# A change to a kernel

A Trainium2 kernel in raw Bass. Each change is traced through the code before it is run; then its result is given, and at the end why.

## The inputs

From the reference program:

~~~python
D_MODEL = 2048
BATCH = 1
SEQ = 256
DEPTH = 2
HEAD_DIM = 128
MIX_WIDTH = 2048
Q_BLOCK = 128
ROPE_THETA = 10000.0
EPS = 1e-6
MASKED = -1e30
FORCED = 1e9
NSA_HEADS = 8
NSA_KV_GROUPS = 2
NSA_CMP_LEN = 32
NSA_CMP_STRIDE = 16
NSA_CMP_HIDDEN = 256
NSA_SEL_LEN = 64
NSA_SEL_TOPN = 16
NSA_WINDOW = 512
DIFF_HEADS = 4
DIFF_QK_DIM = 64
DIFF_V_DIM = 128
DSA_HEADS = 12
DSA_KV_HEADS = 4
IDX_HEADS = 16
IDX_DIM = 64
DSA_TOPK_MAX = 256
MEM_HEADS = 4
MEM_LEN = 256
EVEN_SPLITS = (
    NSA_HEADS * HEAD_DIM,
    6 * NSA_KV_GROUPS * HEAD_DIM,
    NSA_HEADS * 3,
    NSA_HEADS * HEAD_DIM,
    DIFF_HEADS * 2 * DIFF_QK_DIM,
    DIFF_HEADS * 2 * DIFF_QK_DIM,
    DIFF_HEADS * DIFF_V_DIM,
    DIFF_HEADS * DIFF_V_DIM,
    MEM_HEADS * HEAD_DIM,
    MEM_HEADS * HEAD_DIM,
)
EVEN_IN = sum(EVEN_SPLITS)
ODD_IN = sum(ODD_SPLITS)
DEPTH_2 = 1
POOL_WIDTH = 1024
POOL_WINDOWS = (2, 4, 8, 16)
POOL_GROUPS = len(POOL_WINDOWS)
POOL_GROUP = POOL_WIDTH // POOL_GROUPS
def setup_inputs(seed=0):
    out = dict(first_inputs(seed))
    for name, value in second_inputs(seed + 1).items():
        if name != "x":
            out[name + "_2"] = value
    return out
def setup_inputs(seed=0):
    import zlib
    import numpy as np
    out = dict(_drawn_inputs(seed))
    spreads = {}
    factors = {'norm_gain': 3.049,
     'mem_norm_gain': 8.0,
     'mem_qk_gain': 8.0,
     'nsa_qk_gain': 8.0,
     'diff_qk_gain': 5.539,
     'diff_lambda': 7.103,
     'diff_subln_gain': 6.381,
     'dsa_qk_gain': 8.0,
     'g_mix_2': 4.806,
     'g_cross_2': 8.0,
     'g_mem_2': 8.0,
     'g_ffn_2': 64.0,
     'g_final_2': 7.839}
    for name, (base, spread) in spreads.items():
        noise = np.random.default_rng([zlib.crc32(name.encode()), seed]).standard_normal(out[name].shape)
        drawn = base * np.exp(spread * noise) if base else spread * noise
        out[name] = __import__('jax').numpy.asarray(drawn.astype(out[name].dtype))
    for name, factor in factors.items():
        out[name] = (out[name] * factor).astype(out[name].dtype)
    return out
~~~

## The kernel

This version passes the check below. Parts that the changes do not touch are left out, as marked.

~~~python
import math
from contextlib import ExitStack
import concourse.bass as bass
from concourse import mybir
import numpy as np
F32 = mybir.dt.float32
F32R = mybir.dt.float32r
BF16 = mybir.dt.bfloat16
I32 = mybir.dt.int32
U32 = mybir.dt.uint32
ALU = mybir.AluOpType
ACT = mybir.ActivationFunctionType
AX = mybir.AxisListType.X
P = 128
D = 2048
S = 256
NT = S // P
KC = D // P
DH = 128
# ... lines 20 to 22 left out
RAW = 4
COLS = 512
STEP_GZ, STEP_CI = 352, 368
N_CMP, CMP_STRIDE, CMP_LEN, CMP_HID = 15, 16, 32, 256
E1 = 128
EA_KV, EA_G, EA_Z, EB, EM, EVEN_IN = 1024, 2560, 2584, 3608, 5656, 6680
# ... lines 29 to 70 left out
        self.src, self.shape = src, shape
# ... lines 72 to 75 left out
def build_in(nc, A, out, ctx):
# ... lines 77 to 98 left out
    def W(off, *shape):
        n = int(np.prod(shape))
        assert off + n <= WORK, (off, shape)
        v = work[:, off:off + n]
        if len(shape) == 2:
            v = v.rearrange("p (a b) -> p a b", a=shape[0])
        elif len(shape) == 3:
            v = v.rearrange("p (a b c) -> p a b c", a=shape[0], b=shape[1])
        return v
# ... lines 108 to 111 left out
    evac_act = sem("evac_act")
    evac_dve = sem("evac_dve")
# ... lines 114 to 118 left out
    both = sem("both")
# ... lines 120 to 124 left out
    dve_step = sem("dve_step")
# ... lines 126 to 144 left out
    late_in = sem("late_in")
# ... lines 146 to 187 left out
    class Gemm:
        def __init__(self, w, c0, c1, dst, step=COLS, order=(0, 1, 2, 3)):
            self.step, self.order = step, order
            self.first = len(items) // 4
            self.dst = dst
            self.widths = []
            self.act0, self.dve0 = evacs[-1]
            self.adds = dst is None
            for c in range(c0, c1, step):
                n = min(step, c1 - c)
                self.widths.append(n)
                evacs.append((evacs[-1][0] + (not self.adds), evacs[-1][1] + 1))
                for j in order if c == c0 else range(4):
                    at = 4 * KC // 4 * P * c + j * P * 4 * n
                    items.append(Item(w[at:at + P * 4 * n].rearrange("(p x) -> p x", p=P), (4, n)))
    class OutGemm:
        def __init__(self, w, parts, columns):
            self.first, self.parts = len(items) // 4, parts
            self.act0, self.dve0 = evacs[-1]
            self.steps = [[(j, c, j == part[0], j == part[-1]) for c in cols for j in part]
                          for part, cols in zip(parts, columns)]
            for j, c, _, _ in self.steps[0] + self.steps[1]:
                at = 4 * KC // 4 * P * COLS * c + j * P * 4 * COLS
                items.append(Item(w[at:at + P * 4 * COLS].rearrange("(p x) -> p x", p=P), (4, COLS)))
            evacs.append((evacs[-1][0], evacs[-1][1] + 8))
        def part(self, p):
            return 4 * self.first + p * len(self.steps[0]), 4 * p, self.steps[p]
# ... lines 215 to 221 left out
    BQT, BKT = W(8192, 8, S), W(10240, 4, S)
    A_PROJ = W(11520, NT, 3608)
    AQT, AKT = W(4096, 8, S), W(6144, 4, S)
    RAWT, WINDOWS = W(10240, 4, S), Y[:, :, 0:1024]
# ... lines 226 to 231 stand in the diff
    IQT, IKZ = W(14496, 8, S), W(16544, 2, S)
    def part(name, k):
        return A[f"{name}.{k}"]
    g_memkv = [None, None]
# ... lines 236 to 240 left out
    g_akv = Gemm(part("even_w", EA_KV), 0, EA_G - EA_KV, A_PROJ[:, :, EA_KV:EA_G])
    g_b = Gemm(part("even_w", EB), 0, EM - EB, B_PROJ)
    g_aq = Gemm(part("even_w", 0), 0, EA_KV, A_PROJ[:, :, 0:EA_KV])
# ... lines 244 to 249 left out
    g_gz = Gemm(part("even_w", EA_G), 0, EB - EA_G, A_PROJ[:, :, EA_G:EB], STEP_GZ)
# ... lines 251 to 279 left out
    QTR = 32
# ... lines 281 to 291 left out
    class Turn:
        def __init__(self, blocks, split=False, dve_only=False):
            self.first, self.blocks, self.split = len(turn_counts) - 1, blocks, split
            for b, (_, outs) in enumerate(blocks):
# ... lines 296 to 303 left out
    def head_turn(srcs, dst, scale=None):
# ... lines 305 to 310 left out
    def row_turn(src, gain, quarters=(0, 1, 2, 3), shift=0):
# ... lines 312 to 329 left out
    def heads_of(t, c0, n, dh=DH):
        return [t[:, :, c0 + h * dh:c0 + (h + 1) * dh] for h in range(n)]
    def plain_units(n_heads, qT, kT, vs, dst, mask=None, causal_keys=False, kind="plain", gate=None):
        us = []
        for t in range(NT):
            for h in range(0, n_heads, 2):
                us.append(dict(tile=t, nk=(t + 1) if causal_keys else NT, kind=kind,
# ... lines 337 to 339 left out
                               dst=dst(t, h), gate=None if gate is None else gate(t, h)))
        return us
    G_MEM, G_X0, G_X1, G_MIX, G_MEM2, G_CROSS, G_FFN = range(7)
    plan = {}
# ... lines 344 to 375 left out
    KCN = W(22352, 2, P)
# ... lines 377 to 380 left out
    ROPE_C = W(23952, 256)
# ... lines 382 to 475 left out
    gsm = sb("gsm", [P, 4, P])
# ... lines 477 to 483 left out
    def _(sp):
# ... lines 485 to 487 left out
        for n in range(n_static):
# ... lines 489 to 495 left out
            dst = raw[:, n % RAW, 0:it.size]
            sp.dma_start(dst, it.src).then_inc(landed[n % RAW], 16)
# ... lines 498 to 502 left out
        for n, (what, q) in enumerate(order):
            base, src = n_static + QTR * n, uu if what == "U" else vv
            if (what, q) == ("V", HALVED):
                for k in range(2):
                    with sp.Fori(0, HLOOPS) as i:
                        for s in range(RAW):
                            sp.wait_ge(lo_done, 4 * i + (base + 16 * k + s - RAW + 1))
# ... lines 510 to 513 left out
            with sp.Fori(0, QTR // RAW) as i:
                for s in range(RAW):
                    sp.wait_ge(lo_done, 4 * i + (base + s - RAW + 1))
                    sp.dma_start(raw[:, s], src[bass.ds(4 * i + (q * QTR + s), 1)].rearrange("a p c -> p (a c)")
                                 ).then_inc(landed[s], 16)
        for t in range(NT):
            sp.wait_ge(dve_out, t + 1)
            sp.dma_start(out[0, t * P:(t + 1) * P, 1024:2048], x[:, t, 1024:2048]).then_inc(out_done, 16)
    AT_MK_ROOTS, AT_MK_HEADS, AT_MK_TURN = 2, 3, 5
# ... lines 523 to 530 stand in the diff
    AT_ROPE, AT_TURN, AT_SCORES, AT_SQUARES, AT_C_KEYS, AT_ROOTS, AT_HEADS = 13, 17, 21, 26, 30, 36, 37
    class Steps:
        def __init__(self, eng, s):
            self.eng, self.s, self.n, self.phase = eng, s, 0, 0
            self.sq = 0
# ... lines 536 to 549 left out
        def begin(self, g):
            self.slot, self.base = -1, g if isinstance(g, int) else 4 * g.first
        def until(self, slot):
            while self.slot < slot:
                yield
        def meet_at(self, slot):
            self.arrive()
            yield from self.until(slot)
            self.wait_all()
        def pair_at(self, slot):
            self.pairs += 1
            self.eng.drain().then_inc(both, 1)
            yield from self.until(slot)
            self.eng.wait_ge(both, 2 * self.pairs)
        def pair(self):
            self.pairs += 1
            self.eng.drain().then_inc(both, 1)
            self.eng.wait_ge(both, 2 * self.pairs)
        def hand(self):
            self.eng.drain().then_inc(handed, 1)
        def take(self):
            self.hands += 1
            self.eng.wait_ge(handed, self.hands)
        def side(self, program, n):
            if program is not None:
                self.slot = n - self.base
                next(program, None)
        def rest(self, program):
            self.slot = 10 ** 6
            for _ in program:
                pass
    @block.tensor
    def _(pe):
        st = Steps(pe, None)
        turns = {}
        def turn_pair(name):
            if name not in turns:
                turns[name] = [turn_steps(plan[name]), 0]
            steps, pair = turns[name]
            if name == "mem0":
                pe.wait_ge(mem_half, 32)
                if pair >= 2:
# ... lines 592 to 600 left out
            if name in ("x1", "x2"):
                pe.wait_ge(evac_dve, g_out[name == "x2"].dve0 + 4 + pair + 1)
            if name == "x3":
                pe.wait_ge(evac_dve, g_out2.dve0 + 8)
            next(steps)
            turns[name][1] += 1
        def gemm(g, side=None, turned=None, turning=None):
# ... lines 608 to 632 left out
            def emptied(i):
                if not isinstance(i, int) or g.dve0 + i - 1 > 0:
                    if not g.adds:
                        pe.wait_ge(evac_act, i + (g.act0 - 1))
                    pe.wait_ge(evac_dve, i + (g.dve0 - 1))
# ... lines 638 to 653 left out
        def out_part(g, p, rows=None, ahead=0, turning=None, side=None):
            first, sum0, steps = g.part(p)
# ... lines 656 to 658 left out
            for m, (j, c, begins, ends) in enumerate(steps):
                n = first + m
                if begins:
                    pe.wait_ge(evac_act, g.act0 - (n_sum == 0))
                    pe.wait_ge(evac_dve, g.dve0 + n_sum - 1)
# ... lines 664 to 686 left out
        def turn_steps(T):
            for b, (srcs, outs) in enumerate(T.blocks):
                n = T.first + b
                if n >= 4:
                    a, d = turn_counts[n - 3]
                    if a:
                        pe.wait_ge(turn_act, a)
                    if d:
                        pe.wait_ge(turn_dve, d)
                for i, s in enumerate(srcs):
                    rows, w = s.shape[0], s.shape[-1]
                    mm = pe.transpose(ps[0:w, 4 + n % 4, i * P:i * P + rows], s, ident[0:rows, 0:rows])
                mm.then_inc(turn_ready, 1)
                if b % 2 == 1:
                    yield
# ... lines 702 to 769 left out
        def cross_side():
            yield
            pe.wait_ge(evac_act, g_xk.act0 + 1)
            pe.wait_ge(evac_dve, g_xk.dve0 + 1)
            yield from turn_steps(plan["xk"])
        def memory_side(l):
            yield from st.until(AT_MEM_TURN + 1)
            st.take()
# ... lines 778 to 783 left out
        def qk_phases():
            for _ in range(3):
                st.meet()
        def cmp_gemm(side):
            for j in range(2):
                pe.wait_ge(evac_act, cmp_act0 - 1 + j)
                pe.wait_ge(evac_dve, cmp_dve0 - 1 + j)
# ... lines 791 to 805 left out
        def first_side():
            yield from memory_side(0)
            yield from st.until(AT_RAW)
            pe.wait_ge(evac_act, g_akv.act0 + 1)
            pe.wait_ge(evac_dve, g_akv.dve0 + 1)
# ... lines 811 to 813 left out
            st.take()
# ... lines 815 to 819 left out
            yield from st.until(AT_CH)
            attended(plan["ab"])
            pe.wait_ge(evac_act, cmp_act0 + 2)
            yield from turn_steps(plan["cht"])
            turned(plan["cht"])
            for j in range(2):
                for g in range(2):
                    for c in range(2):
                        mm = pe.matmul(ps[0:N_CMP, 7, (2 * j + g) * P:(2 * j + g + 1) * P],
                                       CHT[:, j, c, g * 16:g * 16 + N_CMP], W2[:, j, c], start=(c == 0), stop=(c == 1),
                                       skip_group_check=True)
            mm.then_inc(cmp_ready, 1)
            yield from st.until(AT_ROWS)
            st.take()
            yield from st.until(AT_KCT)
# ... lines 835 to 841 stand in the diff
            if r == 0:
                for t in range(NT):
                    for h in range(8):
                        mm = pe.matmul(ps[:, 2, t * P + h * 16:t * P + h * 16 + N_CMP], AQT[:, h, t * P:(t + 1) * P],
                                       KCT[:, h // 4, 0:N_CMP], start=(t + h == 0), stop=True, skip_group_check=True)
# ... lines 847 to 885 left out
        def index_side():
            yield from memory_side(1)
            yield from st.until(AT_TURN + 1)
            st.take()
# ... lines 890 to 905 left out
        for _ in range(3):
# ... lines 907 to 923 left out
        pe.wait_ge(evac_dve, g_out[0].dve0 + 4)
        for r, _ in enumerate(attend_steps(plan["as"])):
# ... lines 926 to 958 left out
        out_part(g_out2, 1, rows="y2", ahead=2, turning=("mem2", (3, 5, 6)))
# ... lines 960 to 972 left out
        for j in range(4):
            n = 4 * co_first + j
            pe.wait_ge(lo_done, n + 1)
            for t in range(NT):
                o = ps[:, 2 * (j % 2) + t, :]
                if j >= 2 and t == 0:
                    pe.wait_ge(evac_dve, co_dve0 + j - 1)
# ... lines 980 to 990 left out
        pe.wait_ge(evac_dve, co_dve0 + 4)
        scaled_pair(0)
        scaled_pair(1)
        def key_scores(g):
            if g == 0:
                turned(plan["sk"])
            pe.wait_ge(evac_act, pq_act0 + g + 1)
            pe.wait_ge(evac_dve, pq_dve0 + g + 1)
# ... lines 999 to 1007 left out
        for g in range(4):
            if g >= 2:
                pe.wait_ge(evac_act, pq_act0 + g - 1)
                pe.wait_ge(evac_dve, pq_dve0 + g - 1)
# ... lines 1012 to 1146 left out
    SS, RR, NEG, RSUM, RINV, LAMC, M8 = 0, 64, 132, 140, 148, 156, 168
    ANG_R, ANG_CS = W(18528, NT, 2, 16), W(19648 + 32, NT, 2, 16)
    def sm(a, n=1):
        return small[:, a:a + n]
    def hv(ap, h):
        return ap.rearrange("p (h d) -> p h d", h=h)
    def head_jobs(t, c0, n, dh, g, scale=1.0, rope=True, step=None):
        step = step or n
        return [(t[:, tile, c0 + h * dh:c0 + (h + step) * dh], step, dh, g, scale, rope, tile)
                for h in range(0, n, step) for tile in range(NT)]
    SCALE = DH ** -0.5
    J_mk = head_jobs(MKV, 0, 4, DH, 1, 1.0, False) + head_jobs(MKV1, 0, 4, DH, 2, 1.0, False)
    J_mq = head_jobs(M_PROJ, 0, 4, DH, 3, SCALE, False)
# ... lines 1160 to 1166 stand in the diff
    ROPE64 = W(23440, NT, 128)
    ROPE_IN = W(14496, NT, 256)
    ROPE64_IN = W(21632, NT, 128)
    @block.scalar
    def _(act):
        st = Steps(act, act_step)
# ... lines 1173 to 1175 left out
        def load(dst, src):
            act.dma_start(dst, src).then_inc(late_in, 16)
            late[0] += 16
        def loaded():
            act.wait_ge(late_in, late[0])
# ... lines 1181 to 1198 left out
        def turn_pair(name):
            if name not in turns:
                turns[name] = turn_steps(plan[name])
            next(turns[name])
        def gemm(g, side=None, turned=None, turning=None, rows=None):
            def evac(i):
# ... lines 1205 to 1208 left out
                dst = g.dst[1 + i][:, 0, 0:w] if isinstance(g.dst, tuple) else g.dst[:, 0, i * g.step:i * g.step + w]
                act.wait_ge(norm_r, norms[0])
                act.activation(dst, ps[:, 2 * par, 0:w], ACT.Copy, scale=sm(NR)).then_inc(evac_act, 1)
            for i in range(len(g.widths)):
                for j in range(4):
# ... lines 1214 to 1216 left out
                    if rows is not None:
# ... lines 1218 to 1225 left out
        def out_part(g, p, rows=None, fore=0, turning=None, side=None):
            first, sum0, steps = g.part(p)
            for _ in range(fore):
# ... lines 1229 to 1239 left out
        def norm_part(rows, slot, short):
# ... lines 1241 to 1244 left out
            if slot == (2 if short else 4):
                act.wait_ge(norm_var, norms[0])
                act.activation(sm(NSD, 2), sm(NSUM, 2), ACT.Sqrt).then_inc(norm_sd, 1)
# ... lines 1248 to 1250 left out
        def turn_steps(T):
            for b, (srcs, outs) in enumerate(T.blocks):
                n = T.first + b
                if T.split:
                    act.wait_ge(turn_ready, n + 1)
                    for hi, lo, (c0, c1), gain in outs:
                        act.activation(hi, ps[:, 4 + n % 4, c0:c1], ACT.Copy,
                                       scale=1.0 if gain is None else gain).then_inc(turn_act, 1)
                elif n % 2 == 0:
                    act.wait_ge(turn_ready, n + 1)
                    for dst, (r0, r1), (c0, c1), scale in outs:
                        src = ps[r0:r1, 4 + n % 4, c0:c1]
                        if len(dst.shape) == 3:
                            src = src.rearrange("p (a b) -> p a b", a=dst.shape[1])
                        act.activation(dst, src, ACT.Copy, scale=scale or 1.0).then_inc(turn_act, 1)
                if b % 2 == 1:
                    yield
# ... lines 1268 to 1296 left out
        def squares(jobs, sq=SQ):
            for j, (src, n, dh, *_, where) in enumerate(jobs):
                if sqs[0]:
                    act.wait_ge(sq_free, sqs[0])
                rows = src.shape[0]
                dst = W(sq, n * dh)[0:rows]
                if len(src.shape) == 3:
                    dst = hv(dst, n)
                act.activation(dst, src, ACT.Square).then_inc(sq_ready, 1)
                sqs[0] += 1
                if j % 2 == 1:
                    yield
        def qk(jobs, tables=(), mid=None, end=None):
# ... lines 1310 to 1315 left out
            tot = sum(j[1] for j in jobs)
# ... lines 1317 to 1329 left out
        def keys_side():
            act.wait_ge(evac_dve, g_memkv[1].dve0 + 2)
# ... lines 1332 to 1334 left out
            tot = sum(j[1] for j in J_mk)
# ... lines 1336 to 1344 left out
        def memory_side(l):
            loaded()
            act.wait_ge(evac_dve, g_m[l].dve0 + 2)
            yield from squares(J_mq)
            yield from st.pair_at(AT_MEM_ROOTS)
            tot = sum(j[1] for j in J_mq)
            act.activation(sm(SS, tot), sm(SS, tot), ACT.Sqrt)
            if l == 0:
# ... lines 1353 to 1358 left out
                load(ROPE_A, A["rope128"])
                load(PET, A["pe_t"])
                load(W2, A["cmp_w2"])
                load(ROPE_C, A["rope_cmp"])
# ... lines 1363 to 1365 left out
            loaded()
# ... lines 1367 to 1377 left out
        def first_side():
# ... lines 1379 to 1382 left out
            loaded()
            yield from st.until(AT_K - 1)
            yield from st.pair_at(AT_K)
            act.wait_ge(evac_dve, g_akv.dve0 + 3)
            yield from squares(J_ak)
            yield from st.until(AT_K_ROOTS - 1)
            yield from st.pair_at(AT_K_ROOTS)
            tot = sum(j[1] for j in J_ak)
            act.activation(sm(SS, tot), sm(SS, tot), ACT.Sqrt)
            yield from st.pair_at(AT_K_HEADS)
            yield from st.until(AT_B_SQUARES)
            act.wait_ge(evac_dve, g_b.dve0 + 2)
            yield from squares(J_b)
            yield from st.until(AT_B_ROOTS - 1)
            yield from st.pair_at(AT_B_ROOTS)
            tot = sum(j[1] for j in J_b)
            act.activation(sm(SS, tot), sm(SS, tot), ACT.Sqrt)
# ... lines 1400 to 1408 left out
            yield from turn_steps(plan["bq"])
            yield from turn_steps(plan["bk"])
            yield from st.until(AT_B)
            steps = attend_steps(plan["ab"])
# ... lines 1413 to 1422 stand in the diff
            yield from turn_steps(plan["cht"])
            yield from st.until(AT_SUB - 1)
            yield from st.pair_at(AT_SUB)
            yield from squares(J_sub)
            yield from st.until(AT_SUB_ROOTS - 1)
            yield from st.pair_at(AT_SUB_ROOTS)
            tot = sum(j[1] for j in J_sub)
            act.activation(sm(SS, tot), sm(SS, tot), ACT.Sqrt)
            silu(B_PROJ[:, :, 1536:2048])
# ... lines 1432 to 1442 stand in the diff
                                  ).then_inc(vbd_in, 16)
# ... lines 1444 to 1456 stand in the diff
                act.activation(PC, PC, ACT.Exp).then_inc(comp_exp, 1)
            if r == 6:
                act.wait_ge(comp_mm, 2)
                act.activation(PCT, ps[:, 3, 0:2 * P].rearrange("p (t k) -> p t k", t=NT), ACT.Copy
# ... lines 1461 to 1468 left out
        def pool_side():
            yield from st.until(AT_ANGLES - 1)
            loaded()
# ... lines 1472 to 1482 left out
            loaded()
# ... lines 1484 to 1486 left out
        def index_side():
            yield from memory_side(1)
            yield from st.until(AT_ROPE - 1)
            loaded()
# ... lines 1491 to 1497 left out
            for v in range(16):
# ... lines 1499 to 1502 left out
                if v % 2 == 1 and st.slot == AT_SQUARES - 1:
                    yield from st.pair_at(AT_SQUARES)
                    act.wait_ge(evac_act, g_c.act0 + 3)
                    act.wait_ge(evac_dve, g_c.dve0 + 3)
                    sums = squares(J_c, SQ_C)
                elif v % 2 == 1:
                    if st.slot in (AT_SQUARES, AT_SQUARES + 1):
                        next(sums)
                    yield
            yield from st.until(AT_C_KEYS)
            load(ROPE_IN, A["rope128"])
            act.wait_ge(evac_act, g_c.act0 + 4)
            act.wait_ge(evac_dve, g_c.dve0 + 4)
            yield from sums
            loaded()
            yield from st.until(AT_ROOTS - 1)
            yield from st.pair_at(AT_ROOTS)
            tot = sum(j[1] for j in J_c)
# ... lines 1521 to 1523 left out
            act.wait_ge(evac_dve, g_cz.dve0 + 3)
# ... lines 1525 to 1551 left out
        def hidden(j):
            act.wait_ge(item_used, 4 * cmp_first + 4 * j + 4)
            act.activation(CH[0:32, j], ps[0:32, 2 * ((cmp_first + j) % 2), 0:CMP_HID], ACT.Silu).then_inc(evac_act, 1)
# ... lines 1555 to 1565 left out
        for r, _ in enumerate(attend_steps(plan["as"])):
# ... lines 1567 to 1608 left out
        out_part(g_out2, 1, rows="y2", fore=2, turning=("mem2", (3, 5, 6)))
# ... lines 1610 to 1625 left out
        def squared(j):
            act.wait_ge(evac_dve, co_dve0 + j + 1)
# ... lines 1628 to 1638 left out
        act.activation(sm(NSD, 2), sm(NSUM, 2), ACT.Sqrt).then_inc(norm_sd, 1)
# ... lines 1640 to 1649 left out
        def pq_evac(g):
            act.wait_ge(item_used, 4 * (pq_first + g) + 4)
            act.activation(PQT[:, 4 * g:4 * g + 2], ps[:, 2 * (g % 2), :].rearrange("p (a t) -> p a t", a=2),
                           ACT.Copy).then_inc(evac_act, 1)
# ... lines 1654 to 1757 left out
        for t in range(NT):
# ... lines 1759 to 1763 left out
            act.activation(sm(138 + t), sm(136 + t), ACT.Sqrt).then_inc(fin_sd, 1)
# ... lines 1765 to 1772 left out
    def _(pool):
# ... lines 1774 to 1780 left out
    def _(dve):
        st = Steps(dve, dve_step)
# ... lines 1783 to 1807 left out
        def gemm(g, side=None, turned=None, turning=None, normed=False):
            def evac(i):
# ... lines 1810 to 1815 left out
                else:
                    dst = g.dst[1 + i][:, 1, 0:w] if isinstance(g.dst, tuple) else g.dst[:, 1, i * g.step:i * g.step + w]
                    e = dve.tensor_scalar(dst, ps[:, 2 * par + 1, 0:w], sm(NR + 1), None, ALU.mult)
                e.then_inc(evac_dve, 1)
# ... lines 1820 to 1833 left out
        def out_part(g, p, rows=None, fore=0, turning=None, side=None):
            first, sum0, steps = g.part(p)
            n_sum = sum0
            def evac(m):
# ... lines 1838 to 1841 left out
                e.then_inc(evac_dve, 1)
# ... lines 1843 to 1868 left out
        def turn_steps(T):
            for b, (srcs, outs) in enumerate(T.blocks):
                n = T.first + b
                if T.split:
                    for m, (hi, lo, (c0, c1), gain) in enumerate(outs):
                        dve.wait_ge(turn_act, turn_counts[n + 1][0])
                        src = ps[:, 4 + n % 4, c0:c1]
                        if gain is None:
                            dve.tensor_tensor(lo, src, hi.bitcast(F32), ALU.subtract).then_inc(turn_dve, 1)
                        else:
                            dve.scalar_tensor_tensor(out=lo, in0=src, scalar=gain, in1=hi.bitcast(F32),
                                                     op0=ALU.mult, op1=ALU.subtract).then_inc(turn_dve, 1)
                elif n % 2 == 1:
                    dve.wait_ge(turn_ready, n + 1)
                    for dst, (r0, r1), (c0, c1), scale in outs:
                        src = ps[r0:r1, 4 + n % 4, c0:c1]
                        if len(dst.shape) == 3:
                            src = src.rearrange("p (a b) -> p a b", a=dst.shape[1])
                        if scale:
                            dve.tensor_scalar(dst, src, scale, None, ALU.mult).then_inc(turn_dve, 1)
                        else:
                            dve.tensor_copy(dst, src).then_inc(turn_dve, 1)
                if b % 2 == 1:
                    yield
        def attend(T):
            for _ in attend_steps(T):
                pass
        def attend_steps(T):
            N = len(T.units)
            lag = 2 if T.aside and not T.rework else 3
            for r in range(N + lag):
                if r < N:
# ... lines 1901 to 1903 left out
                    dve.tensor_reduce(sm(NEG + 2 * (n % 4), 2), hv(ps[:, units[n]["bank"], 0:2 * w], 2), AX, ALU.max,
                                      negate=True).then_inc(m_ready, 1)
                if 1 <= r <= N:
# ... lines 1907 to 1910 left out
                    if u["kind"] == "dilated":
                        pb = PB[:, n % 2, :, 0:w]
                        done(dve.tensor_tensor(pb, pb, COUNT[:, u["tile"], 0:w].unsqueeze(1).broadcast_to([P, 2, w]),
# ... lines 1914 to 1929 left out
                if r >= lag:
# ... lines 1931 to 1935 left out
                    o = hv(ps[:, 7 if T.aside else n % 2, 0:nv * P], nv)
                    if u["kind"] == "gated" and not u["sets"]:
                        for i in range(2):
                            y = u["dst"][:, i * P:(i + 1) * P]
                            e = dve.scalar_tensor_tensor(out=y, in0=o[:, i], scalar=sm(RINV + c + i), in1=y,
                                                         op0=ALU.mult, op1=ALU.add)
                    elif u["kind"] == "diff":
                        e = dve.tensor_copy(u["dst"], o[:, 0])
                    else:
                        e = dve.tensor_tensor(hv(u["dst"], 2), o,
                                              sm(RINV + c, 2).unsqueeze(2).broadcast_to([P, 2, P]), ALU.mult)
                    e.then_inc(o_used, 1)
                yield
            dve.wait_ge(o_used, T.first + N)
# ... lines 1950 to 1964 stand in the diff
            dve.tensor_tensor(nb[:, :, half:dh], na[:, :, 0:half], b(Sn[:, half:dh], half), ALU.mult)
            if n * dh > 512:
                yield
            done(dve.tensor_tensor(nc_, na, b(C, dh), ALU.mult))
            done(dve.tensor_tensor(dst, nc_, nb, ALU.add))
# ... lines 1970 to 1976 stand in the diff
                sqs[0] += 1
                dve.wait_ge(sq_ready, sqs[0])
                rows = src.shape[0]
                dve.tensor_reduce(small[0:rows, SS + off:SS + off + n], hv(W(sq, n * dh)[0:rows], n), AX,
# ... lines 1981 to 1986 left out
            for (src, n, dh, *_), o in zip(jobs, offs):
                rows = src.shape[0]
                v = small[0:rows, SS + o:SS + o + n]
                dve.tensor_scalar(v, v, 1.0 / dh, EPS, ALU.mult, ALU.add)
            if at:
                yield from st.until(at[0] - 1)
                yield from st.pair_at(at[0])
                if mid:
                    mid()
                yield from st.pair_at(at[1])
            else:
                st.meet()
                if mid:
                    mid()
                st.meet()
            done(dve.reciprocal(sm(RR + off0, off - off0), sm(SS + off0, off - off0)))
            table_of = None
            for k, ((src, n, dh, g, scale, rope, where), o) in enumerate(zip(jobs, offs)):
                rows = src.shape[0]
                r = small[0:rows, RR + o:RR + o + n]
                src = src if len(src.shape) == 3 else hv(src, n)
# ... lines 2008 to 2018 stand in the diff
                        dve.tensor_tensor(tab[:, :, 0:dh], base[:, :, 0:dh], bb(gb), ALU.mult)
                        dve.tensor_tensor(tab[:, :, dh:dh + half], base[:, :, dh:dh + half], bb(gb[:, half:dh]),
                                          ALU.mult)
                        done(dve.tensor_tensor(tab[:, :, dh + half:2 * dh], base[:, :, dh + half:2 * dh],
                                               bb(gb[:, 0:half]), ALU.mult))
# ... lines 2024 to 2033 stand in the diff
                    done(dve.tensor_tensor(src, na, gsm[:, g, 0:dh].unsqueeze(1).broadcast_to([rows, n, dh]),
                                           ALU.mult))
                    if jobs is J_sub and k == len(J_sub) - 1:
                        gate_by(Y[:, :, 1024:1536], B_PROJ[:, :, 1536:2048])
            if not at:
# ... lines 2039 to 2041 left out
        def keys_side():
            yield from qk_steps(J_mk, None, None, at=(AT_MK_ROOTS, AT_MK_HEADS))
            yield from st.until(AT_MK_TURN - 1)
            yield from st.pair_at(AT_MK_TURN)
            st.hand()
# ... lines 2047 to 2052 left out
        def memory_side(l):
            yield from qk_steps(J_mq, None, None, at=(AT_MEM_ROOTS, AT_MEM_HEADS))
            yield from st.until(AT_MEM_TURN - 1)
            yield from st.pair_at(AT_MEM_TURN)
            st.hand()
# ... lines 2058 to 2062 left out
        def windows(j):
            t4 = WINDOWS[:, j].rearrange("p (l g c) -> p l g c", l=CMP_LEN, g=2)
            src = RAWT[:, 2 * j:2 * j + 2]
            for g in range(2):
                w = src[:, g].rearrange("p (c l) -> p l c", l=CMP_STRIDE)
                for h in range(2):
                    e = dve.tensor_tensor(t4[:, 16 * h:16 * h + 16, g, 0:N_CMP], w[:, :, h:h + N_CMP],
                                          PET[:, j, 16 * h:16 * h + 16].unsqueeze(2).broadcast_to([P, 16, N_CMP]),
# ... lines 2071 to 2081 left out
        def first_side():
# ... lines 2083 to 2095 left out
            yield from qk_steps(J_ak, None, ROPE_A, at=(AT_K_ROOTS, AT_K_HEADS))
# ... lines 2097 to 2100 left out
            yield from qk_steps(J_b, lambdas, None, at=(AT_B_ROOTS, AT_B_HEADS))
            yield from st.until(AT_B_TURN - 1)
            yield from st.pair_at(AT_B_TURN)
            st.hand()
# ... lines 2105 to 2109 left out
            yield from turn_steps(plan["bq"])
            yield from turn_steps(plan["bk"])
            yield from st.until(AT_B)
            steps = attend_steps(plan["ab"])
# ... lines 2114 to 2125 stand in the diff
            yield from st.pair_at(AT_SUB)
            heads = qk_steps(J_sub, None, None, at=(AT_SUB_ROOTS, AT_SUB_HEADS))
            while st.slot < AT_KCN:
                next(heads)
                yield
            next(heads)
# ... lines 2132 to 2134 left out
            for g in range(2):
                dve.tensor_copy(KCN[0:N_CMP, g], ps[0:N_CMP, 7, g * P:(g + 1) * P])
                dve.tensor_copy(VCR[0:N_CMP, g], ps[0:N_CMP, 7, (2 + g) * P:(3 + g) * P])
            st.hand()
            yield from heads
# ... lines 2140 to 2159 stand in the diff
        VB, MX = W(24752, NT, 16), W(24784, NT, 8)
        def bh8(ap):
            return ap.unsqueeze(1).broadcast_to([P, 8, N_CMP])
        def compressed(r):
            if r == 1:
                done(dve.tensor_scalar(VB, VIS, -1.0, -MASKED, ALU.add, ALU.mult))
                dve.wait_ge(comp_mm, 1)
                for t in range(NT):
                    pc = PC[:, t].rearrange("p (h c) -> p h c", h=8)[:, :, 0:N_CMP]
                    sc = ps[:, 2, t * P:(t + 1) * P].rearrange("p (h c) -> p h c", h=8)[:, :, 0:N_CMP]
                    done(dve.tensor_tensor(pc, sc, bh8(VIS[:, t, 0:N_CMP]), ALU.mult))
                    done(dve.tensor_tensor(pc, pc, bh8(VB[:, t, 0:N_CMP]), ALU.add))
                    done(dve.tensor_reduce(MX[:, t], pc, AX, ALU.max))
                    e = dve.tensor_tensor(pc, pc, MX[:, t].unsqueeze(2).broadcast_to([P, 8, N_CMP]), ALU.subtract)
                e.then_inc(comp_soft, 1)
            if r == 3:
                dve.wait_ge(comp_exp, 1)
                for t in range(NT):
                    pc = PC[:, t].rearrange("p (h c) -> p h c", h=8)
                    done(dve.tensor_tensor(pc, pc, VIS[:, t].unsqueeze(1).broadcast_to([P, 8, 16]), ALU.mult))
# ... lines 2180 to 2182 left out
                    e = dve.tensor_tensor(pc, pc, MX[:, t].unsqueeze(2).broadcast_to([P, 8, 16]), ALU.mult)
# ... lines 2184 to 2201 left out
        def rotate_part(c0):
            for t in range(NT):
                v = hv(D_PROJ[:, t, c0:c0 + 1024], 8)
                cs = ANG_CS[:, t, 0].unsqueeze(1).broadcast_to([P, 8, 16])
                sn = ANG_CS[:, t, 1].unsqueeze(1).broadcast_to([P, 8, 16])
                x1, x2 = v[:, :, 0:16], v[:, :, 16:32]
                r = [hv(W(18624 + 128 * i, 128), 8) for i in range(4)]
# ... lines 2209 to 2254 left out
        def index_side():
# ... lines 2256 to 2258 left out
            for t in range(NT):
                for h in range(2):
                    v = hv(C_PROJ[:, t, 2560 + 512 * h:3072 + 512 * h], 8)
                    rotate(v, v, 8, 64, ROPE64_IN[:, t, 0:64], ROPE64_IN[:, t, 64:128])
                    rotate(C_PROJ[:, t, 3584:3648].unsqueeze(1), IK2[:, t, 64 * h:64 * h + 64].unsqueeze(1), 1, 64,
# ... lines 2264 to 2272 left out
            st.hand()
# ... lines 2274 to 2278 left out
            for v in range(16):
# ... lines 2280 to 2285 left out
                        in1=causal[:, t] if b + i == 0 else accs[t], op0=ALU.mult, op1=ALU.add)
                    if i == 0:
                        done(e)
                e.then_inc(rel_used, 1)
# ... lines 2290 to 2296 stand in the diff
                    yield
            a, o = accs, [W(SCR + 1536, S), W(SCR, S)]
            best = [sm(M8, 8), sm(M8 + 8, 8)]
            for r in range(8):
# ... lines 2301 to 2307 left out
                if st.slot == AT_C_KEYS:
                    next(heads)
# ... lines 2310 to 2314 left out
            yield from heads
# ... lines 2316 to 2335 left out
        gemm(g_aq, side)
# ... lines 2337 to 2342 left out
        st.pair()
        for r, _ in enumerate(attend_steps(plan["as"])):
            compressed(r)
        gate_by(Y[:, :, 0:1024], A_PROJ[:, :, 2584:3608])
        st.pair()
        st.hand()
# ... lines 2349 to 2380 left out
        out_part(g_out2, 1, rows="y2", fore=2, turning=("mem2", (3, 5, 6)))
# ... lines 2382 to 2394 left out
        for j in range(4):
# ... lines 2396 to 2400 left out
            e.then_inc(evac_dve, 1)
# ... lines 2402 to 2417 left out
        def pq_evac(g):
            dve.wait_ge(item_used, 4 * (pq_first + g) + 4)
            dve.tensor_copy(PQT[:, 4 * g + 2:4 * g + 4], ps[:, 2 * (g % 2) + 1, :].rearrange("p (a t) -> p a t", a=2)
                            ).then_inc(evac_dve, 1)
# ... lines 2422 to 2507 left out
        for _ in choosing:
# ... lines 2509 to 2542 left out
        def weave(q, g):
            def step(i, s, last=False):
# ... lines 2545 to 2669 left out
    rows = [a.pop("mem_norm_gain")[None], a.pop("norm_gain")] + [
        a.pop(k) for k in ("g_mix_2", "g_mem_2", "g_cross_2", "g_ffn_2")]
# ... lines 2672 to 2678 left out
    def cut(w, step=COLS):
        rows, width = w.shape
# ... lines 2681 to 2690 left out
    for c0, c1, step in ((EM, EVEN_IN, COLS), (EB, EM, COLS), (EA_KV, EA_G, COLS), (0, EA_KV, COLS), (EA_G, EB, STEP_GZ)):
        a[f"even_w.{c0}"] = cut(w[:, c0:c1], step)
    w = a.pop("odd_w_in")[0]
    for c0, c1, step in ((OM, ODD_IN, COLS), (OI, OZ, STEP_CI), (0, OI, COLS), (OZ, OM, COLS)):
# ... lines 2695 to 2712 left out
~~~

## The check

Each version is built for the chip and then run in the instruction-level simulator with its race detector on. The run must end, and the outputs must be finite and agree with the reference within bounds. A version can fail by a data race, a semaphore race, a deadlock, NaN or inf, wrong values, a read of memory that it has not written, or a refusal by the build. The simulator fills memory that was never written with NaN and refuses most reads of bytes that still belong to an earlier tile.

## Change 1, to the kernel above

~~~diff
--- before.py
+++ after.py
@@ -226,6 +226,7 @@
     SCR = 18736
     SQ, TA, TB_ = SCR, SCR + 768, SCR + 1536
     TAB = SCR + 2304
+    AQ_SCRATCH = (4096, 4608, 6144, 6656)
     C_PROJ = W(4096, NT, 5200)
     SQ_C = 4096 + 3664
     CQT = W(14496, 12, S)
@@ -523,8 +524,9 @@
     AT_MEM_ROOTS, AT_MEM_HEADS, AT_MEM_TURN, AT_MEM = 2, 3, 4, 6
     AT_RAW, AT_K, AT_K_ROOTS, AT_K_HEADS = 13, 17, 19, 20
     AT_B_SQUARES, AT_B_ROOTS, AT_B_HEADS, AT_B_TURN, AT_B, AT_BLK = 24, 26, 27, 31, 35, 36
+    AT_AQ, AT_AQ_ROOTS, AT_AQ_HEADS = 40, 42, 43
     AT_CH, AT_SUB, AT_SUB_ROOTS, AT_SUB_HEADS, AT_KCN, AT_ROWS = 47, 48, 49, 50, 49, 52
-    AT_CMP, AT_CMP_ROOTS, AT_CMP_HEADS, AT_KCT, AT_GATES, AT_QK = 51, 54, 55, 57, 58, 60
+    AT_CMP, AT_CMP_ROOTS, AT_CMP_HEADS, AT_KCT, AT_GATES, AT_QK = 51, 52, 53, 56, 58, 57
     AT_DQ_TURN, AT_DILATED = 1, 5
     AT_C_SILU = 44
     AT_ANGLES, AT_POOL, AT_POOLED, AT_DQ, AT_DK = 6, 10, 14, 18, 26
@@ -835,7 +837,6 @@
             st.take()
             yield from turn_steps(plan["kct"])
             yield from st.until(AT_QK)
-            st.take()
             yield from turn_steps(plan["aq"])
             yield from turn_steps(plan["ak"])
         def compressed(r):
@@ -1160,7 +1161,8 @@
     J_b = head_jobs(B_PROJ, 0, 8, 64, 0, 64 ** -0.5) + head_jobs(B_PROJ, 512, 8, 64, 1)
     J_sub = head_jobs(Y, 1024, 4, DH, 2, 0.8, False)
     J_ak = head_jobs(A_PROJ, EA_KV + 512, 2, DH, 2) + head_jobs(A_PROJ, EA_KV + 1024, 2, DH, 3)
-    J_cmp_aq = [(KCN[0:N_CMP], 2, DH, 1, 1.0, True, "cmp")] + head_jobs(A_PROJ, 0, 8, DH, 0, SCALE, step=4)
+    J_aq = head_jobs(A_PROJ, 0, 8, DH, 0, SCALE, step=4)
+    J_cmp = [(KCN[0:N_CMP], 2, DH, 1, 1.0, True, "cmp")]
     ROPE_A = W(24240, NT, 256)
     J_c = head_jobs(C_PROJ, 0, 12, DH, 0, SCALE, step=6) + head_jobs(C_PROJ, 1536, 4, DH, 1)
     ROPE = ROPE_A
@@ -1413,10 +1415,27 @@
             while st.slot < AT_BLK:
                 next(steps)
                 yield
+            queries = squares(J_aq, AQ_SCRATCH[0])
             for m in range(2, 8):
                 block(m)
                 next(steps)
+                if st.slot == AT_AQ:
+                    act.wait_ge(evac_act, g_aq.act0 + 2)
+                    act.wait_ge(evac_dve, g_aq.dve0 + 2)
+                if st.slot >= AT_AQ:
+                    next(queries)
                 yield
+            while st.slot < AT_AQ_ROOTS:
+                next(queries, None)
+                yield
+            next(steps, None)
+            st.pair()
+            tot = sum(j[1] for j in J_aq)
+            act.activation(sm(SS, tot), sm(SS, tot), ACT.Sqrt)
+            yield
+            next(steps, None)
+            st.pair()
+            yield
             yield from steps
             loaded()
             yield from st.until(AT_CH)
@@ -1432,11 +1451,10 @@
             yield from st.pair_at(AT_SUB_HEADS)
             yield from st.until(AT_CMP - 1)
             yield from st.pair_at(AT_CMP)
-            yield from squares(J_cmp_aq)
+            yield from squares(J_cmp)
             yield from st.until(AT_CMP_ROOTS - 1)
             yield from st.pair_at(AT_CMP_ROOTS)
-            tot = sum(j[1] for j in J_cmp_aq)
-            act.activation(sm(SS, tot), sm(SS, tot), ACT.Sqrt)
+            act.activation(sm(SS, 2), sm(SS, 2), ACT.Sqrt)
             for g in range(2):
                 for r in range(4):
                     act.dma_start(VBD[64 * g + 16 * r:64 * g + 16 * r + N_CMP, r * P:(r + 1) * P], VCR[0:N_CMP, g]
@@ -1444,13 +1462,13 @@
             yield from st.pair_at(AT_CMP_HEADS)
             yield from st.until(AT_KCT)
             yield from turn_steps(plan["kct"])
+            yield from st.until(AT_QK)
+            yield from turn_steps(plan["aq"])
+            yield from turn_steps(plan["ak"])
             yield from st.until(AT_GATES)
             act.wait_ge(evac_dve, g_gz.dve0 + 3)
             act.activation(GATE, A_PROJ[:, :, EA_G:EA_Z], ACT.Sigmoid)
             silu(A_PROJ[:, :, EA_Z:EB])
-            yield from st.until(AT_QK)
-            yield from turn_steps(plan["aq"])
-            yield from turn_steps(plan["ak"])
         def compressed(r):
             if r == 2:
                 act.wait_ge(comp_soft, 1)
@@ -1950,15 +1968,15 @@
         def rotate(*args):
             for _ in rotate_steps(*args):
                 pass
-        def rotate_steps(src, dst, n, dh, C, Sn, r=None, rows=P):
+        def rotate_steps(src, dst, n, dh, C, Sn, r=None, rows=P, ta=TA, tb=TB_):
             half = dh // 2
             if r is not None:
-                na = hv(W(TA, n * dh)[0:rows], n)
+                na = hv(W(ta, n * dh)[0:rows], n)
                 done(dve.tensor_tensor(na, src, r.unsqueeze(2).broadcast_to([rows, n, dh]), ALU.mult))
             else:
                 na = src
-            nb = hv(W(TB_, n * dh)[0:rows], n)
-            nc_ = hv(W(TA, n * dh)[0:rows], n) if r is None else dst
+            nb = hv(W(tb, n * dh)[0:rows], n)
+            nc_ = hv(W(ta, n * dh)[0:rows], n) if r is None else dst
             def b(ap, w):
                 return ap.unsqueeze(1).broadcast_to([rows, n, w])
             dve.tensor_tensor(nb[:, :, 0:half], na[:, :, half:dh], b(Sn[:, 0:half], half), ALU.mult)
@@ -1970,7 +1988,8 @@
         def qk(jobs, mid=None):
             for _ in qk_steps(jobs, mid, ROPE):
                 pass
-        def qk_steps(jobs, mid, rope_table, at=None, off0=0, sq=SQ):
+        def qk_steps(jobs, mid, rope_table, at=None, off0=0, scratch=(SQ, TA, TB_, TAB)):
+            sq, ta, tb, table = scratch
             off = off0
             offs = []
             for src, n, dh, g, scale, rope, where in jobs:
@@ -2008,11 +2027,11 @@
                 if rope:
                     if table_of != (g, where == "cmp"):
                         table_of = (g, where == "cmp")
-                        tab = W(TAB, NT, 2 * dh)
+                        tab = W(table, NT, 2 * dh)
                         gb = gsm[:, g, 0:dh]
                         base = rope_table if dh == DH else ROPE64
                         if where == "cmp":
-                            tab, base = W(TAB, 1, 2 * dh), ROPE_C.unsqueeze(1)
+                            tab, base = W(table, 1, 2 * dh), ROPE_C.unsqueeze(1)
                         tiles, half = tab.shape[1], dh // 2
                         def bb(ap):
                             return ap.unsqueeze(1).broadcast_to([P, tiles, ap.shape[-1]])
@@ -2024,10 +2043,10 @@
                         if scale != 1.0:
                             done(dve.tensor_scalar(tab, tab, scale, None, ALU.mult))
                     i = 0 if where == "cmp" else where
-                    yield from rotate_steps(src, src, n, dh, tab[0:rows, i, 0:dh], tab[0:rows, i, dh:2 * dh], r, rows)
+                    yield from rotate_steps(src, src, n, dh, tab[0:rows, i, 0:dh], tab[0:rows, i, dh:2 * dh], r, rows, ta, tb)
                     yield
                 else:
-                    na = hv(W(TA, n * dh)[0:rows], n)
+                    na = hv(W(ta, n * dh)[0:rows], n)
                     done(dve.scalar_tensor_tensor(out=na, in0=src, scalar=scale,
                                                   in1=r.unsqueeze(2).broadcast_to([rows, n, dh]),
                                                   op0=ALU.mult, op1=ALU.mult))
@@ -2114,12 +2133,17 @@
             while st.slot < AT_BLK:
                 next(steps)
                 yield
+            heads = qk_steps(J_aq, None, ROPE_A, at=(AT_AQ_ROOTS, AT_AQ_HEADS), scratch=AQ_SCRATCH)
             for m in range(2, 8):
                 block(m)
                 next(steps)
+                if st.slot >= AT_AQ:
+                    next(heads)
                 yield
-            yield from steps
-            yield from st.until(AT_CH)
+            while st.slot < AT_CH:
+                next(steps, None)
+                next(heads, None)
+                yield
             for _ in turn_steps(plan["cht"]):
                 pass
             yield from st.until(AT_SUB - 1)
@@ -2140,20 +2164,10 @@
             st.hand()
             yield from st.until(AT_CMP - 1)
             yield from st.pair_at(AT_CMP)
-            heads = qk_steps(J_cmp_aq, None, ROPE_A, at=(AT_CMP_ROOTS, AT_CMP_HEADS))
-            while st.slot < AT_CMP_HEADS:
-                next(heads)
-                yield
-            next(heads)
+            yield from qk_steps(J_cmp, None, None, at=(AT_CMP_ROOTS, AT_CMP_HEADS))
             st.hand()
-            yield
-            while st.slot < AT_KCT:
-                next(heads)
-                yield
-            for _ in turn_steps(plan["kct"]):
-                pass
-            yield from heads
-            st.hand()
+            yield from st.until(AT_KCT)
+            yield from turn_steps(plan["kct"])
             yield from st.until(AT_QK)
             yield from turn_steps(plan["aq"])
             yield from turn_steps(plan["ak"])
@@ -2290,7 +2304,7 @@
                 dve.wait_ge(rel_used, v + 1)
                 if v % 2 == 1 and st.slot == AT_SQUARES - 1:
                     yield from st.pair_at(AT_SQUARES)
-                    heads = qk_steps(J_c, None, ROPE_IN, at=(AT_ROOTS, AT_HEADS), sq=SQ_C)
+                    heads = qk_steps(J_c, None, ROPE_IN, at=(AT_ROOTS, AT_HEADS), scratch=(SQ_C, TA, TB_, TAB))
                 elif v % 2 == 1:
                     if st.slot in (AT_SQUARES, AT_SQUARES + 1):
                         next(heads)
~~~

### Trace

**Step 1. The hunks, in order.**
- `AQ_SCRATCH = (4096, 4608, 6144, 6656)`: four new places in the work buffer.
- Slots: `AT_AQ` 40, roots 42, heads 43. The cmp roots/heads/KCT move to 52, 53, 56, and `AT_QK` from 60 to 57.
- PE: one `st.take()` before `aq` is gone.
- `J_cmp_aq` is split into `J_aq` (4 jobs of 4 heads) and `J_cmp` (1 job of 2 heads).
- ACT, block loop: squares of `J_aq` into offset 4096, two `st.pair()` calls, one Sqrt on `SS`.
- ACT, cmp: squares of `J_cmp`, Sqrt on 2 columns. The `aq`/`ak` turns now precede the gates.
- `rotate_steps` and `qk_steps`: scratch offsets become arguments.
- DVE: `heads` of `J_aq` runs beside the attention steps. The cmp part is shortened and one hand is removed.
- The `J_c` call passes the same offsets as a tuple.

**Step 2. Do the hands still match the takes?** Before, DVE handed after the sub heads, after the cmp job and after the remaining query jobs. PE took at `AT_ROWS`, at `AT_KCT` and at `AT_QK`. Now one `st.hand()` and one `st.take()` are gone, and two of each remain. PE's `aq` transposes read `A_PROJ`, which DVE finishes before `AT_CH`. The hand taken at `AT_KCT` comes later on DVE and carries a `drain()`, so the reads are covered. This balance holds.

**Step 3. Slot walk on ACT.** `block(m)` for m = 2..7 runs at slots 36..41.
- m = 6 is slot 40: waits `g_aq.act0 + 2` and `g_aq.dve0 + 2`, then `next(queries)` squares jobs 0 and 1 (yield at `j % 2 == 1`).
- m = 7 is slot 41: jobs 2 and 3.
- Slot 42: the `while` ends at once; `next(steps, None)`, `st.pair()`, Sqrt over tot = 16, yield.
- Slot 43: steps, the second `st.pair()`, yield.

**Step 4. The same walk on DVE.** Slots 40 and 41 run the reductions, provided the left-out lines yield every second job as ACT does. At slot 42 `next(heads)` reaches `st.until(41)`, which falls through, then `pair_at(42)`: drain, increment, wait. Next comes `pair_at(43)`: drain, increment, yield. At slot 43 it waits, takes the reciprocal, builds the table and rotates job 0.

Jobs 1, 2 and 3 fall in slots 44, 45 and 46, because `if n * dh > 512` is false at 512. The loop `while st.slot < AT_CH` runs to 46, so the last rotation just fits.

**Step 5. Can the pairs deadlock or be met by wrong increments?** Each side adds two increments and two waits on `both`. DVE's early second increment follows its wait for both first ones, so no `wait_ge(both, 2 * pairs)` is met by a mixture. Both engines run `next(steps)` before the pair in slot 42, in the same attention round. No cycle appears.

**Step 6. Is the scratch free?** The squares take 4096..4607, `ta` 4608..5119, `tb` 6144..6655, the table 6656..7167. `AQT` covers 4096..6143 and `AKT` 6144..7167; both are written only by the later `aq`/`ak` turns.

The other tenant would be `B_PROJ`, whose definition is left out. Its size, NT × 2048 = 4096, matches the gap before `BQT` at 8192. If it starts at 4096, the four pieces are its query and key columns of the two tiles, which `bq` and `bk` have already transposed. ACT and DVE have waited on `turn_ready` for those turns. Under that layout columns 1024 and up (v and the gate) are untouched. No conflict is shown.

**Step 7. Small columns.** `J_aq` uses `SS` 0..15 and `RR` 64..79; the running attention uses `NEG` 132, `RSUM` 140 and `RINV` 148. They are disjoint. `J_sub` starts at slot 48, after the last rotation.

**Step 8. `J_cmp` with `rope_table` None.** `base = rope_table` gives None, but `where == "cmp"` replaces it with `ROPE_C` before use. Sqrt on `sm(SS, 2)` covers 128 partitions, of which 15 are fresh; the others hold old J_sub roots there. Only the 15 rows reach the result through `small[0:rows, ...]`.

**Step 9. What else does the moved rotation read?** At slot 43 DVE reads `ROPE_A` and `gsm[:, 0, 0:128]`, the gain for g = 0. `ROPE_A` was loaded in `memory_side(0)`, with `loaded()` following, and `J_ak` already used it. Who wrote `gsm[:, 0]`?

`J_b` uses g = 0 and 1 with dh = 64 for the differential queries and keys: `gsm[:, g, 0:dh]`. `J_aq` uses g = 0 with dh = 128 for the compressed-sparse queries, a different gain in the same bytes. Likewise g = 2 serves `J_ak` and later `J_sub`. So `gsm` must be refilled after `J_b`'s last read, that is after about slot 27..31.

**Step 10. Where is that refill waited for?** ACT's `load` is a DMA with `.then_inc(late_in, 16)`, and `loaded()` is its wait. The first-side `loaded()` before `AT_K` comes before `J_b`'s squares and cannot cover the refill. The next printed one is `yield from steps` / `loaded()` / `yield from st.until(AT_CH)`, after the attention.

The printed lines between these two contain no load, so that wait has a purpose only if loads sit in left-out lines 1400 to 1408, around `AT_B_TURN`. That fits the gain refill. Those lines are not shown, so a wait there too cannot be excluded.

**Step 11. The old and new order around it.** Before, the g = 0 gain was first read in the cmp part: `loaded()` on ACT, then `pair_at(AT_SUB)`, then `pair_at(AT_CMP)`, then DVE's table. The wait travelled to DVE through the pairs.

Now DVE's `dve.tensor_tensor(tab..., bb(gb), ...)` is at slot 43, after the two new pairs. On ACT both pairs stand before `loaded()`, which is reached only after the second pair and the rest of `steps`. No printed wait on `late_in` precedes DVE's read. The Trainium skill's DMA page says the ordering an author has is the completion semaphore, with all data landed only at the full increment. Time elapsed since the issue does not order the read.

**Step 12. Remaining places.** The `aq` turns before the gates keep the block order of ACT and DVE identical (`kct`, `aq`, `ak`). `GATE` and the silu are consumed after the later `st.pair()`. Slots 56 to 58 lie near the end of the stream. The `J_c` tuple keeps its old values.

**Step 13. Weighing.** Counts, slots and scratch appear to close. The weak place is DVE's read of `gsm[:, 0]` for `J_aq`, moved ahead of the `loaded()` that seems to guard its refill. The detector would report a DMA write unordered with that read, on every schedule. Values would probably be right by timing, so the race would be met first. The doubt is whether left-out lines already wait. The forecast is a data race.

Verdict before the run: it fails with a data race (chance of passing: 35 in 100).

### Result

The version failed with a data race.

~~~text
RaceCondition: Single-core race (core 0)
READ(gsm) without proper synchronization with prior op WRITE(gsm) that updates late_in to 288, but this READ only waited on late_in >= 256. The prior op is SDMA packets on HWDGE queue of Activation (qActDynamicHW) engines 0,1,2,3,4,5,6,7,8,9,10,11,12,13,14,15 (#21 on engine 0).
Prior Instruction I-12946 : ACT DMACopy wait:S[both]>=24 out=[dt.float32@gsm_set:[[512, 128], [1, 128]]] in=[dt.float32@in_nsa_qk_gain_set:[[0, 128], [1, 128]]] queue=qActDynamicHW mode=Copy oob_is_err=True cce_op=AluOpType.bypass single_packet=False ant_dge_precooked=True  update:S[late_in]+=16
Current Instruction I-16390 : DVE TensorTensor wait:S[dve_step]>=82 out=[dt.float32@work_set+6656:[[24928, 128], [256, 2], [1, 128]]] in=[dt.float32@work_set+24240:[[24928, 128], [256, 2], [1, 128]], dt.float32@gsm_set:[[512, 128], [0, 2], [1, 128]]] op=AluOpType.mult 
~~~

## Trying a fix

Step 11 names this fault. The WRITE(gsm) of in_nsa_qk_gain takes late_in to 288. The DVE TensorTensor builds the J_aq table at work+6656, with late_in known only to 256. ACT needs loaded() before the second pair, whose drain precedes the increment DVE awaits.

~~~diff
--- before.py
+++ after.py
@@ -1435,4 +1435,5 @@
             yield
             next(steps, None)
+            loaded()
             st.pair()
             yield
~~~

The new wait uses ACT's running total of issued loads, so it covers the write to 288, and the second pair carries it to DVE before the table is built. It waits only for DMAs already issued and changes no pair, hand or slot count. The later loaded() stays. The remaining risk is a second fault behind the first, likely around the scratch over B_PROJ or the moved turns, but the walks closed. Chance of passing: 76 in 100.

The patched version passed the check.

The run confirms the wait for the simulator's check, though the patched version was not run on a chip. The patch cures the fault and keeps the earlier query job. It gives up a little freedom: ACT and, through the pair, DVE wait for all loads counted so far. The later `loaded()` has no printed load between it and the new one. A `loaded()` on ACT before the first of the two new pairs would by the code also come before DVE's read.

## Why change 1 failed

Here the reader needs the DMA's full count, which the Trainium skill's page "DMA: Bandwidth & Descriptors" makes the proof of landing. Before the change, ACT's `loaded()` after the attention steps and the pairs at `AT_SUB` and `AT_CMP` carried it to the `J_cmp_aq` tables. A chip has the same gap: a late DMA would give old gains; whether it is late there is not run.

The trace in hindsight. The forecast before the first run was right. Steps 9 to 11 decided it and hold: `gsm` is refilled, and both new pairs stand before `loaded()`.

Step 10 inferred the refill from left-out lines; the message confirms a DMA into `gsm`. Its placing around `AT_B_TURN` stays unproved. Step 6 guessed the layout of `B_PROJ`; the patched version keeps the same scratch and passes, which settles that doubt for the simulator.

Step 2 miscounts. DVE also calls `st.hand()` after the copies into `KCN` and `VCR`, before `yield from heads`, so three printed hands remain in that stretch against the two printed takes. The printed lines alone do not show the balance. That one of each was removed is true, and the patched version keeps both removals.

To carry over. When a job is moved earlier in a stream, list each DMA-filled buffer that it reads and find the completion wait, on whichever engine makes it, together with the handshake that carries it to the reader before the new place.
